# A change to a kernel

A Trainium2 kernel in Tile. Each change is traced through the code before it is run; then its result is given, and at the end why.

## The inputs

From the reference program:

~~~python
D_MODEL = 1024
BATCH = 1
SEQ = 256
DEPTH = 2
HEAD_DIM = 64
N_HEADS = 4
BRANCH_WIDTH = N_HEADS * HEAD_DIM
N_BRANCHES = 4
Q_BLOCK = 128
RMS_EPS = 1e-6
DSW_PATTERNS = ((128, 1), (512, 4), (2048, 16))
MLA_Q_RANK = 192
MLA_KV_RANK = 128
MLA_NOPE_DIM = 64
MLA_ROPE_DIM = 32
MLA_V_DIM = 64
ROPE_THETA = 10000.0
NSA_CMP_BLOCK = 32
NSA_CMP_STRIDE = 16
NSA_CMP_HIDDEN = 128
NSA_SEL_BLOCK = 64
NSA_TOP_N = 16
NSA_WINDOW = 512
NSA_KV_DIM = 64
NSA_FORCE_SCORE = 1e9
N_ALIBI_HEADS = 8
D_IN = sum(w for _, w in IN_SPLITS)
N_MIXERS = 2
N_ATTN_LAYERS = (DEPTH + 1) // 2
N_RWKV_LAYERS = DEPTH // 2
DA_HEADS = 8
DA_HEAD_DIM = D_MODEL // (2 * DA_HEADS)
DA_QBLOCK = 128
RMS_EPS_2 = 1e-5
RW_HEAD = 64
RW_HEADS = D_MODEL // RW_HEAD
RW_DECAY_LORA = max(32, int(round(1.8 * D_MODEL ** 0.5 / 32)) * 32)
RW_AAA_LORA = max(32, int(round(1.8 * D_MODEL ** 0.5 / 32)) * 32)
RW_MV_LORA = max(32, int(round(1.3 * D_MODEL ** 0.5 / 32)) * 32)
RW_GN_EPS = 64e-5
MOE_GROUPS = 4
def setup_inputs(seed=0):
    out = dict(first_inputs(seed))
    for name, value in second_inputs(seed + 1).items():
        if name != "x":
            out[name + "_2"] = value
    return out
def setup_inputs(seed=0):
    import zlib
    import numpy as np
    out = dict(_drawn_inputs(seed))
    spreads = {}
    factors = {'mla_q_norm': 7.563,
     'mla_kv_norm': 4.418,
     'nsa_b1': 8.0,
     'nsa_b2': 6.786,
     'b_merge': 8.0,
     'attn_subln_g_2': 6.259,
     'rw_w1_2': 8.0,
     'rw_w2_2': 8.0,
     'rw_a0_2': 5.66,
     'rw_k_k_2': 8.0,
     'rw_k_a_2': 7.034,
     'rw_lnx_g_2': 22.492,
     'rw_lnx_b_2': 24.318,
     'moe_rg_b_2': 8.0,
     'moe_re_b_2': 8.0}
    for name, (base, spread) in spreads.items():
        noise = np.random.default_rng([zlib.crc32(name.encode()), seed]).standard_normal(out[name].shape)
        drawn = base * np.exp(spread * noise) if base else spread * noise
        out[name] = __import__('jax').numpy.asarray(drawn.astype(out[name].dtype))
    for name, factor in factors.items():
        out[name] = (out[name] * factor).astype(out[name].dtype)
    return out
~~~

## The kernel

This version passes the check below. Parts that the changes do not touch are left out, as marked.

~~~python
import math
from contextlib import ExitStack
import numpy as np
import concourse.bass as bass
import concourse.tile as tile
from concourse import mybir
F32 = mybir.dt.float32
F32R = mybir.dt.float32r
I32 = mybir.dt.int32
AF = mybir.ActivationFunctionType
OP = mybir.AluOpType
AX = mybir.AxisListType
PSUM = bass.MemoryType.PSUM
D = 1024
S = 256
NEG = 1.0e30
SPLITS = (
    ("a_q", 256), ("a_k", 256), ("a_v", 256), ("a_gate", 256),
    ("b_cq", 192), ("b_ckv", 128), ("b_kpe", 32), ("b_gate", 256),
    ("c_q", 256), ("c_kc", 64), ("c_vc", 64), ("c_ks", 64),
    ("c_vs", 64), ("c_kw", 64), ("c_vw", 64), ("c_g", 12),
    ("c_gate", 256),
    ("d_q", 256), ("d_k", 256), ("d_v", 256), ("d_gate", 256),
)
def _kn(w):
    k, n = w.shape
    return w.reshape(k // 128, 128, n).transpose(1, 0, 2)
def _col(v):
    return np.ascontiguousarray(v.reshape(-1, 128).T)
# ... lines 30 to 35 left out
NAMES_A = ["q0", "k0", "v0", "v1", "q1", "k1", "q2", "k2", "v2", "v3", "q3", "k3", *_four("wo")]
NAMES_R = ("lw0", "lw1", *_four("v"), *_four("r"), "lg2", *_four("k"), *_four("wo"))
BASE_A = 2 * len(NAMES1)
BASE_R = BASE_A + len(NAMES_A)
def _block1_layer(inp, l):
# ... lines 41 to 70 left out
    def put(name, a):
        vec[:a.shape[0], V1[name]:V1[name] + a.shape[1]] = a
# ... lines 73 to 81 left out
    put("pos", np.tile(inp["nsa_pos"][l].transpose(2, 0, 1).reshape(64, 64), (2, 1)))
    return ch, vec
NR_A, NR_B, NR_C = 6, (7, 7), (4, 4)
WB, WB_R = 3, 2
C1 = {}
FMB = 7
DBG = None
# ... lines 89 to 94 left out
    def add(name, a):
        nonlocal off
        a = np.ascontiguousarray(a, np.float32).reshape(128, -1)
        C1[name] = (off, a.shape[1])
        blocks.append(a)
        off += a.shape[1]
# ... lines 101 to 130 left out
COLS = ("fng", "ln1_g0", "ln1_b0", "ln2_g0", "ln2_b0", "ln1_g1", "ln1_b1")
ROWS = ("fng", "ln1_g0", "ln1_b0", "ln2_g0", "ln2_b0", "ln1_g1", "ln1_b1", "ln2_g1", "ln2_b1", "lnx_g", "lnx_b")
# ... lines 133 to 150 left out
def _tables3():
    blocks, off = [], 0
    def add(name, a):
        nonlocal off
        a = np.ascontiguousarray(a, np.float32).reshape(128, -1)
        C3[name] = (off, a.shape[1])
        blocks.append(a)
        off += a.shape[1]
    s, t = np.arange(128)[:, None] % 64, np.arange(64)[None, :]
    same = np.arange(128)[:, None] // 64 == np.arange(128)[None] // 64
# ... lines 161 to 166 left out
    add("jt1", np.tile(join(1)[:64].T, (2, 1)))
# ... lines 168 to 176 left out
def _attn_layer(inp):
    w = inp["attn_w_qkv_2"][0]
    wo = inp["attn_w_o_2"][0]
    un = lambda w, j: _kn(w[:, 256 * j:256 * j + 256]).reshape(128, 2048)
    ws = {"q": w[:, :D], "k": w[:, D:2 * D], "v": w[:, 2 * D:]}
    ch = {f"{n}{i}": un(a, i) for n, a in ws.items() for i in range(4)}
    ch |= {f"wo{i}": _kn(wo[256 * i:256 * i + 256]).reshape(128, 2048) for i in range(4)}
    return [ch[n] for n in NAMES_A]
NSTAT = 4
NCH, NLIVE, NFRONT, KAHEAD, NZ = 3, 3, 14, 3, 2
NBIG = 3
C2 = {}
SHIFT = 1024.0
def _tables2():
    blocks, off = [], 0
    def add(name, a):
        nonlocal off
        a = np.ascontiguousarray(a, np.float32).reshape(128, -1)
        C2[name] = (off, a.shape[1])
        blocks.append(a)
        off += a.shape[1]
# ... lines 198 to 204 left out
    add("bonc", np.tile(bon, 4)[:, None])
    add("natc", np.tile(31.0 - np.arange(32), 4)[:, None])
# ... lines 207 to 212 left out
def layout(inp):
# ... lines 214 to 226 left out
    vec2[:, 0:8] = _col(np.tile(inp["attn_subln_g_2"][0], 8))
# ... lines 228 to 256 left out
class K:
    def __init__(self, ctx, tc, A):
        self.tc, self.nc, self.A = tc, tc.nc, A
        nc = self.nc
        pool = lambda name, bufs, **k: ctx.enter_context(tc.tile_pool(name=name, bufs=bufs, **k))
        self.cst = pool("cst", 1)
        self.ring = pool("ring", NR_A)
# ... lines 264 to 268 left out
        self.nhalf = self.cst.tile([128, 16], F32, name="nhalf")
        nc.vector.memset(self.nhalf, -0.5)
    def dbg(self, name, ap):
        if DBG is None:
            return
        shape = list(ap.shape)
        d = self.nc.dram_tensor("dbg_" + name, shape, F32, kind="ExternalOutput").ap()
        DBG.append("dbg_" + name)
        self.nc.sync.dma_start(d, ap)
    def tab(self, name):
        o, n = C1[name]
        return self.tabt[:, o:o + n]
    def pst(self, shape, dtype, name, tag, bufs=None):
        tag = self.pstags.get(tag, tag)
        return self.ps.tile(shape, dtype, name=name, tag=tag, bufs=self.psbufs[tag])
    def use_psum(self, pool, bufs, tags={}):
        self.ps, self.psbufs, self.pstags = pool, bufs, tags
    def mm_ps(self, tag="mm"):
        return self.pst([128, 2, 256], F32, name="mm", tag=tag)
    def row(self, pool, name, tag="row", c=slice(0, D)):
        n = c.stop - c.start
        t = pool.tile([128, n], F32, name="row", tag=tag, bufs={"u": 1}.get(tag[0], 2))
        i = ROWS.index(name)
        self.nc.sync.dma_start(t, self.A["rows"][i:i + 1, c].to_broadcast([128, n]))
        return t
    def col(self, name):
        i = 96 + 8 * COLS.index(name)
        return self.vec2[:, i:i + 8]
    def ln_stats(self, pool, u, n):
        nc = self.nc
        V = nc.vector
        st = pool.tile([128, 2, D // n, 6], F32, name="lnst", tag="lnst")
        def stats(i, ts=(0, 1)):
            for t in ts:
                h, c = divmod(n * i, 512)
                V.bn_stats(st[:, t, i, :], u[t][h][:, c:c + n])
        def end(x, final=None, late=False):
            mv = pool.tile([128, 2, 2], F32, name="lnmv", tag="lnmv")
            nb = pool.tile([128, 2], F32, name="lnnb", tag="lnnb")
            r = pool.tile([128, 2], F32, name="lnr", tag="lnr")
# ... lines 309 to 340 left out
    def skip(self, acc, x, start):
        for t in range(2):
            for h in range(2):
                self.nc.tensor.matmul(acc[t][h], self.alpha, x[:, t, 512 * h:512 * h + 512], start=start, stop=False,
                                      skip_group_check=True)
    def turn(self, x, out, tag):
        nc = self.nc
        for k2 in range(4):
            ps = self.mm_ps(tag)
            for j in range(2):
                for t in range(2):
                    f = 128 * (2 * k2 + j)
                    nc.tensor.transpose(ps[:, j, 128 * t:128 * t + 128], x[:, t, f:f + 128], self.ident)
            for j in range(2):
                self.rescale(out(2 * k2 + j), ps[:, j], 2 * k2 + j, j)
    def rescale(self, out, src, kk, vector):
        nc = self.nc
        if self.aff is None:
            (nc.vector.tensor_copy if vector else nc.scalar.copy)(out, src)
            return
        g, b = (self.col(n)[:, kk:kk + 1] for n in self.aff)
        if vector:
            nc.vector.tensor_scalar(out, src, g, b, op0=OP.mult, op1=OP.add)
        else:
            nc.scalar.activation(out, src, AF.Identity, scale=g, bias=b)
    def affine(self, x, rows, engine):
        if self.aff is None:
            return
        g, b = rows(self.aff)
        for t in range(2):
            engine.tensor_mul(x[:, t], x[:, t], g)
            engine.tensor_add(x[:, t], x[:, t], b)
    def load(self, i):
        w = self.ring.tile([128, 2048], F32, name="w", tag="w")
        self.nc.sync.dma_start(w, self.A["wd"][i])
        return w
    def split(self, pool, src, n, tag, bufs, shape=None):
        nc = self.nc
        hi = pool.tile([128, n], F32R, name=tag + "h", tag=tag + "h", bufs=bufs)
        lo = pool.tile([128, n], F32R, name=tag + "l", tag=tag + "l", bufs=bufs)
        v = (lambda a: a) if shape is None else (lambda a: a.rearrange("p (k n) -> p k n", k=shape))
        nc.scalar.copy(v(hi), src)
        nc.vector.tensor_sub(v(lo), src, v(hi.bitcast(F32)))
        return hi, lo
    def parts_w(self, pool, w):
        return [lambda h=h: self.split(pool, w[:, 1024 * h:1024 * h + 1024], 1024, "w", self.wb) for h in range(2)]
# ... lines 387 to 389 left out
        def reach(p):
            while len(order) <= p and len(start) < len(names):
                n, mk = seq[len(start)]
                start[n] = len(order)
                order.extend(mk())
        def part(p):
            reach(p + self.wb - 1)
            for i in range(p, min(p + self.wb, len(order))):
                if i not in made:
                    made[i] = order[i]()
            return made[p]
        def unit(name):
            i = names.index(name)
            while name not in start:
                reach(len(order))
            p = start[name]
            reach(len(order))
            n = (start[names[i + 1]] if i + 1 < len(names) else len(order)) - p
            return (part(p + q) for q in range(n))
        return unit
    def mm3(self, out, st, mv, start, stop):
        nc = self.nc
        (sh, sl), (mh, ml) = st, mv
        nc.tensor.matmul(out, sh, mh, start=start, stop=False, skip_group_check=True)
        nc.tensor.matmul(out, sh, ml, start=False, stop=False, skip_group_check=True)
        nc.tensor.matmul(out, sl, mh, start=False, stop=stop, skip_group_check=True)
    def fm(self, ps, w, hT):
        hh, hl = hT
        for i, (wh, wl) in enumerate(w):
            wh, wl = (a.rearrange("p (k n) -> p k n", n=256) for a in (wh, wl))
            for j in range(2):
                c = slice(128 * j, 128 * j + 128)
                for kk in range(4):
                    k = 4 * i + kk
                    self.mm3(ps[:, j, :], (wh[:, kk, c], wl[:, kk, c]), (hh[:, k, :], hl[:, k, :]),
                             k == 0 and j == 0, k == 7)
    def tm(self, ps, w, hT):
        hh, hl = hT
        for i, (wh, wl) in enumerate(w):
            wh, wl = (a.rearrange("p (k n) -> p k n", n=256) for a in (wh, wl))
            for t in range(2):
                c = slice(128 * t, 128 * t + 128)
                for kk in range(4):
                    k = 4 * i + kk
                    self.mm3(ps[:, t, :], (hh[:, k, c], hl[:, k, c]), (wh[:, kk, :], wl[:, kk, :]),
                             k == 0 and t == 0, k == 7)
    def rstd(self, pool, ss, n, eps, cnt):
        nc = self.nc
        v = pool.tile([128, 16], F32, name="rsv", tag="rsv", bufs=4)
        r = pool.tile([128, 16], F32, name="rsr", tag="rsr", bufs=4)
        nc.vector.tensor_scalar(v[:, :cnt], ss, 1.0 / n, eps, op0=OP.mult, op1=OP.add)
        nc.gpsimd.tensor_tensor(r[:, :cnt], v[:, :cnt], self.nhalf[:, :cnt], op=OP.pow)
        return r[:, :cnt]
    def sumsq(self, junk, x, out):
        self.nc.scalar.activation(junk, x, AF.Square, accum_out=out)
    def split_T(self, pool, src, g, name, bufs=1):
        nc = self.nc
        hi = pool.tile([128, 8, 256], F32R, name=name + "h", tag=name + "h", bufs=bufs)
        lo = pool.tile([128, 8, 256], F32R, name=name + "l", tag=name + "l", bufs=bufs)
# ... lines 449 to 465 left out
def softmax_unit(k, pool, sp, strip, gate, norm=True):
    nc = k.nc
    sb = pool.tile([128, 384], F32, name="sb", tag="sb", bufs=3)
    st = pool.tile([128, 8], F32, name="sst", tag="sst", bufs=4)
# ... lines 470 to 484 left out
def transpose_p(k, pool, p, bufs=2):
    nc = k.nc
    ps = k.pst([128, 512], F32, name="ptp", tag="t")
    nc.tensor.transpose(ps[:, 0:128], p[:, 256:384], k.ident)
    nc.tensor.transpose(ps[:, 128:256], p[:, 0:128], k.ident)
    nc.tensor.transpose(ps[:, 256:384], p[:, 128:256], k.ident)
    pt = pool.tile([128, 384], F32, name="pt", tag="pt", bufs=bufs)
    nc.scalar.copy(pt, ps[:, :384])
    return pt
def scores(k, qT, kT):
    nc = k.nc
    sp = k.pst([128, 384], F32, name="sp", tag="s")
    nc.tensor.matmul(sp[:, 0:256], qT[:, 128:256], kT, start=True, stop=True)
    nc.tensor.matmul(sp[:, 256:384], qT[:, 0:128], kT[:, 0:128], start=True, stop=True)
    return sp
def pv(k, o, v0, v1, pt, start=True, stop=True):
    nc = k.nc
    nc.tensor.matmul(o, v0, pt[:, 0:256], start=start, stop=False, skip_group_check=not start)
    nc.tensor.matmul(o[:, 128:256], v1, pt[:, 256:384], start=False, stop=stop, skip_group_check=not start)
def block1_layer(k, P, l, x):
    nc, tc = k.nc, k.tc
    if True:
# ... lines 507 to 509 left out
        hbm = P.tile([128, 32], F32, name="hbm")
        nc.vector.tensor_scalar(hbm, v("bm", 32), 0.5, None, op0=OP.mult)
        ss = P.tile([128, 2], F32, name="ss")
        xs = P.tile([128, 2, D], F32, name="xs", tag="xs")
# ... lines 514 to 522 left out
        def mg(i, j):
            def make():
                if j == 0:
                    brs[i] = ld(f"br{i}")
                m = k.parts_w(P, ld(f"mg{i}{j}"))
                b = brs[i].rearrange("p (k n) -> p k n", k=2)[:, :, 256 * j:256 * j + 256]
                return m + [lambda: k.split(P, b, 512, "b", 2, 2)]
            return f"mg{i}{j}", make
# ... lines 531 to 538 left out
        def fm_unit(c, name, scale=None):
            ps = k.mm_ps()
            k.fm(ps, unit(c), hT)
            o = P.tile([128, 2, 256], F32, name=name, tag="fm", bufs=FMB)
            if scale is None:
                nc.scalar.copy(o, ps)
            else:
                nc.scalar.activation(o, ps, AF.Copy, scale=scale)
            return o
        def tm_unit(c):
            ps = k.mm_ps()
            k.tm(ps, unit(c), hT)
            return ps
# ... lines 552 to 554 left out
        bst = P.tile([128, 8], F32, name="bst")
        gc = P.tile([128, 2, 12], F32, name="gc")
        kpr = P.tile([128, 2, 32], F32, name="kpr")
        rc = tb("ropec").rearrange("p (t e) -> p t e", t=2)
        rs = tb("ropes").rearrange("p (t e) -> p t e", t=2)
        cqn = P.tile([128, 2, 192], F32, name="cqn")
# ... lines 561 to 567 left out
        kp2 = P.tile([128, 2, 32], F32, name="kp2")
# ... lines 569 to 574 left out
        cv = P.tile([128, 2, 128], F32, name="cv")
        nc.scalar.copy(cv, t2[:, :, 0:128])
        ckvn = P.tile([128, 2, 128], F32, name="ckvn")
# ... lines 578 to 583 left out
        av = P.tile([128, 2, 256], F32, name="av", tag="fm", bufs=FMB)
        nc.scalar.copy(av, avp)
        ys = {}
        def attend(i, o_ps):
            o = P.tile([128, 2, 256], F32, name=f"o{i}", tag="oy", bufs=2)
            nc.vector.tensor_copy(o, o_ps)
            ys[i] = o
            k.dbg(f"o{l}{i}", o)
        def o_tile():
            return k.pst([128, 2, 256], F32, name="o", tag="o")
        yT = {}
        mg = P.tile([128, 8, 256], F32, name="mg", tag="xs")
        def gate(i):
            ps = k.mm_ps()
            k.fm(ps, unit("g" + "abcd"[i]), hT)
            sg = P.tile([128, 2, 256], F32, name="sg", tag="g", bufs=3)
# ... lines 600 to 603 left out
            yh = P.tile([128, 2, 256], F32R, name=f"yh{i}", tag="yh", bufs=3)
            yl = P.tile([128, 2, 256], F32R, name=f"yl{i}", tag="yl", bufs=3)
# ... lines 606 to 608 left out
        def merge(i):
            for u4 in range(4):
# ... lines 611 to 620 left out
                tg = P.tile([128, 2, 256], F32, name="tg", tag="g", bufs=3)
# ... lines 622 to 643 left out
        cqT = P.tile([128, 2, 256], F32, name="cqT", tag="fm", bufs=FMB)
# ... lines 645 to 650 left out
        ckT = P.tile([128, 256], F32, name="ckT")
        nc.vector.tensor_scalar(ckT, cT[:, 0, :], v("kvn", 1), None, op0=OP.mult)
        bk = [P.tile([128, 2, 256], F32, name=f"bk{i}", tag="fm", bufs=FMB) for i in range(2)]
# ... lines 654 to 656 left out
        qs = P.tile([128, 2, 4, 96], F32, name="qs")
        q2 = P.tile([128, 4, 32], F32, name="q2")
# ... lines 659 to 672 left out
        bq = [P.tile([128, 2, 256], F32, name=f"bq{i}", tag="fm", bufs=FMB) for i in range(2)]
# ... lines 674 to 688 left out
        bv = P.tile([128, 2, 256], F32, name="bv", tag="fm", bufs=FMB)
# ... lines 690 to 703 left out
        cks = P.tile([128, 2, 256], F32, name="cks", tag="fm", bufs=FMB)
# ... lines 705 to 709 left out
        crh = P.tile([128, 2, 16, 15], F32, name="crh", tag="fm", bufs=FMB)
# ... lines 711 to 722 left out
        u = P.tile([128, 2, 16], F32, name="cu")
        u3 = P.tile([128, 2, 16], F32, name="cu3")
# ... lines 725 to 737 left out
        kcm = P.tile([128, 32], F32, name="kcm")
        vcm = P.tile([128, 4, 32], F32, name="vcm")
# ... lines 740 to 746 left out
        vblk = P.tile([128, 4, 64], F32, name="vblk")
# ... lines 748 to 756 left out
        scb = P.tile([128, 2, 4, 32], F32, name="scb")
        cst = P.tile([128, 2, 8], F32, name="cst")
# ... lines 759 to 777 left out
        cpt = P.tile([128, 256], F32, name="cpt")
# ... lines 779 to 783 left out
        for h in range(4):
            j, b = h // 2, 64 * (h % 2)
            for w in range(2):
                sp = scores(k, cq[b:b + 64, j, :], cks[b:b + 64, w, :])
                gt = P.tile([128, 2], F32, name="gt", bufs=2)
# ... lines 789 to 800 left out
        dv = P.tile([128, 2, 256], F32, name="dv", tag="fm", bufs=FMB)
# ... lines 802 to 804 left out
        for h2 in range(2):
            de = P.tile([128, 2, 384], F32, name="de", tag="de", bufs=2)
# ... lines 807 to 816 left out
            for h in (2 * h2, 2 * h2 + 1):
# ... lines 818 to 829 left out
                at = P.tile([128, 384], F32, name="at", tag="pt", bufs=2)
# ... lines 831 to 839 left out
        mh = P.tile([128, 8, 256], F32R, name="mh", tag="hTh")
        ml = P.tile([128, 8, 256], F32R, name="ml", tag="hTl")
# ... lines 842 to 850 left out
def final_norm(k, P, x):
    nc = k.nc
    ss = P.tile([128, 2], F32, name="fss")
    xs = P.tile([128, D], F32, name="fjunk")
    for t in range(2):
        k.sumsq(xs, x[:, t, :], ss[:, t:t + 1])
    r = k.rstd(P, ss, D, 1e-6, 2)
    nc.scalar.activation(x[:, 0, :], x[:, 0, :], AF.Copy, scale=r[:, 0:1])
    nc.vector.tensor_scalar(x[:, 1, :], x[:, 1, :], r[:, 1:2], None, op0=OP.mult)
    k.aff = "fng"
ALPHA = 4.0 ** 0.25
def attn_layer(k, P, x):
    nc = k.nc
    causal = P.tile([128, 256], F32, name="causal")
    o, n = C1["causal"]
    nc.scalar.dma_start(causal, k.A["tab"][:, o:o + n])
    lam = P.tile([128, 4, 64], F32, name="lam")
    nc.scalar.dma_start(lam, k.A["lam"][0:1, :].to_broadcast([128, 256]).rearrange("p (a b) -> p a b", a=4))
    lj = P.tile([128, 64], F32, name="lj")
    ls = P.tile([128, 4], F32, name="ls")
# ... lines 871 to 877 left out
    sub = P.tile([128, 8], F32, name="sub")
# ... lines 879 to 885 left out
    ojunk = P.tile([128, 128], F32, name="ojunk")
# ... lines 887 to 912 left out
    for i in range(4):
        ps = k.mm_ps()
        k.fm(ps, unit(f"q{i}"), xT)
        q = P.tile([128, 2, 256], F32, name="q", tag="fm", bufs=6)
# ... lines 917 to 919 left out
        kk = P.tile([128, 2, 256], F32, name="kk", tag="fm", bufs=6)
        nc.scalar.copy(kk, ps)
        if i % 2 == 0:
            for h in range(2):
                ps = k.mm_ps()
                k.tm(ps, unit(f"v{i + h}"), xT)
                v = P.tile([128, 2, 256], F32, name="v", tag="v", bufs=3)
# ... lines 927 to 929 left out
        o = P.tile([128, 2, 256], F32, name="os", tag="os", bufs=4)
        oss = P.tile([128, 2, 2], F32, name="oss", tag="oss", bufs=4)
# ... lines 932 to 955 left out
    oT = [P.tile([128, 8, 256], F32R, name="oT", tag="xT" + n) for n in "hl"]
# ... lines 957 to 960 left out
def plan():
    big = list(range(NSTAT, NSTAT + NBIG))
    mid = list(range(NSTAT + NBIG, 32))
    groups = [[(r, 64) for r in range(NSTAT)]]
    while big or mid:
        if big and len(groups) % 2:
            groups.append([(mid.pop(0), 64), (mid.pop(0), 64), (big.pop(0), 128)])
        else:
            groups.append([(mid.pop(0), 64) for _ in range(min(4, len(mid)) - (len(mid) == 5))])
    return groups
class Moe:
    def __init__(self, k, P, l, x):
        self.k, self.P, self.l, self.x = k, P, l, x
        self.nload = 0
        self.rings = [(k.ring2, "w2", NR_B[l]), (k.ring, "w", NR_A), (P, "w3", NR_C[l])]
        self.w = {}
    def slot(self):
        n = self.nload % sum(r[2] for r in self.rings)
        self.nload += 1
        for pool, tag, bufs in self.rings:
            if n < bufs:
                return pool.tile([128, 2048], F32, name="w", tag=tag, bufs=bufs)
            n -= bufs
    def unit(self, src):
        w = self.slot()
        self.k.nc.sync.dma_start(w, src)
        return w
    def rows(self, names):
        w, out = self.slot(), []
        for i, n in enumerate(names):
            j = ROWS.index(n)
            out.append(w[:, D * i:D * i + D])
            self.k.nc.sync.dma_start(out[-1], self.k.A["rows"][j:j + 1].to_broadcast([128, D]))
        return out
    def load(self, r, e):
        we = self.k.A["we"]
        if isinstance(e, int):
            self.w[r] = [self.unit(we[self.l, e, j]) for j in range(6)]
        else:
            self.w[r] = [self.unit(we[self.l, bass.ds(e, 1), j].rearrange("o p n -> (o p) n")) for j in range(6)]
    def tab(self, name):
        o, n = C2[name]
        return self.t2[:, o:o + n]
    def route(self):
# ... lines 1005 to 1009 left out
        ones = self.ones = P.tile([128, 128], F32, name="ones")
        nc.gpsimd.memset(ones, 1.0)
        one_r, before = (P.tile([128, 128], F32R, name=n) for n in ("oner", "bef"))
        nc.gpsimd.tensor_copy(one_r, ones)
        nc.gpsimd.tensor_copy(before, tb("before"))
        xT = P.tile([128, 8, 256], F32, name="xT", tag="xg", bufs=2)
# ... lines 1016 to 1023 left out
        lT = P.tile([128, 512], F32, name="lT", tag="a")[:, 0:256]
# ... lines 1025 to 1028 left out
        V = nc.vector
        sm = lambda name, *sh: P.tile([128, *sh], F32, name=name)
        bc = lambda a, n: a[:, :, None].to_broadcast([128, 2, n])
        wb = lambda name, n: tb(name)[:, None, :].to_broadcast([128, 2, n])
        def first(dst, e, mx, n, wname, tmp, tmx):
            V.tensor_tensor(tmp, e, bc(mx, n), op=OP.is_equal)
            V.tensor_mul(tmp, tmp, wb(wname, n))
            V.tensor_reduce(tmx, tmp, axis=AX.X, op=OP.max)
            V.tensor_tensor(dst, tmp, bc(tmx, n), op=OP.is_equal)
# ... lines 1038 to 1072 left out
        M, G = P.tile([128, 2, 4, 8], F32R, name="M"), sm("G", 2, 4, 8)
# ... lines 1074 to 1095 left out
    def route2(self):
# ... lines 1097 to 1102 left out
        q = P.tile([32, 2, 32], F32, name="rkt")
        c = P.tile([32, 1], F32, name="rkc")
        V.scalar_tensor_tensor(q[:, 0], self.cnt[0:32, 0:32], 32.0, tb("bonr")[0:32], op0=OP.mult, op1=OP.add)
        V.scalar_tensor_tensor(c, self.cnt[0:32, 32:33], 32.0, tb("bonc")[0:32], op0=OP.mult, op1=OP.add)
        self.pgT = P.tile([128, 2, 256], F32, name="pgT")
        V.tensor_copy(self.pgT[0:32], ptp[0:32])
        self.pm = P.tile([32, 32], F32, name="pm")
        R, self.ordi = self.rank(q[:, 0], c, q[:, 1], self.pm, "s")
        self.posR, self.GR = R[:, 0:2], R[:, 2:4]
    def rank(self, row, col, tmp, pm, n):
        k, P, nc = self.k, self.P, self.k.nc
        V, tb = nc.vector, self.tab
        c = P.tile([32, 1], F32, name="rko" + n)
# ... lines 1116 to 1120 left out
        oi = P.tile([32, 32], I32, name="oi" + n)
# ... lines 1122 to 1126 left out
        R = P.tile([128, 4, 32], F32, name="pR" + n)
        V.tensor_copy(R, rp)
        return R, oi
    def excess(self):
        k, P, nc = self.k, self.P, self.k.nc
        V, tb = nc.vector, self.tab
        t = P.tile([32, 32], F32, name="ext")
        self.exc = P.tile([32, 2], F32, name="exc")
# ... lines 1135 to 1140 left out
        self.mxi = P.tile([128, 1], I32, name="mxi")
        V.tensor_copy(self.mxi, ps[:, 0:1])
    def onehot(self, C, pos, dst):
        for t in range(2):
            self.k.nc.vector.tensor_scalar(dst[:, t], self.tab("slot")[:, 0:C], pos[:, t], None, op0=OP.is_equal)
    def slots(self, C, pos, G):
        k, P, nc = self.k, self.P, self.k.nc
        o = P.tile([128, 2, 128], F32, name="o2", tag="o2")
# ... lines 1149 to 1156 left out
        oT = P.tile([128, 256], F32R, name="ohT", tag="ohT", bufs=2)
        nc.scalar.copy(oT, ps[:, 0:256])
        gs = P.tile([128, 1], F32, name="gs", tag="gs", bufs=3)
# ... lines 1160 to 1174 left out
    def xg_tile(self):
        return self.P.tile([128, 8, 256], F32, name="xg", tag="xg", bufs=2)
    def expert(self, C, xg, w, fill, before=lambda: None):
        k, P, nc = self.k, self.P, self.k.nc
        V = nc.vector
        n = 128 // C
        W = 512 // n
# ... lines 1182 to 1195 left out
        a = P.tile([128, 512], F32, name="a", tag="a", bufs=1)[:, 0:W]
# ... lines 1197 to 1203 left out
        aT = P.tile([128, 512], F32, name="aT", tag="aT", bufs=1)
# ... lines 1205 to 1220 left out
    def scaled(self, y, gs):
        k, P, nc = self.k, self.P, self.k.nc
        out = []
        for p in y:
            yh = P.tile([128, 512], F32R, name="yh", tag="yh", bufs=1)
            yl = P.tile([128, 512], F32R, name="yl", tag="yl", bufs=1)
            nc.scalar.activation(yh, p, AF.Copy, scale=gs)
            nc.vector.scalar_tensor_tensor(yl, p, gs, yh.bitcast(F32), op0=OP.mult, op1=OP.subtract)
            out.append((yh, yl))
        return out
    def combine(self, oT, ys, first, last):
        nc = self.k.nc
        for u in range(2):
            (yh, yl), r = (ys[u], slice(0, 128)) if len(ys) == 2 else (ys[0], slice(64 * u, 64 * u + 64))
            for t in range(2):
                o = self.acc[t][u]
                tt = oT[r, 128 * t:128 * t + 128]
                nc.tensor.matmul(o, tt, yh[r], start=first, stop=False, skip_group_check=True)
                nc.tensor.matmul(o, tt, yl[r], start=False, stop=last, skip_group_check=True)
    def overflow(self):
        k, P, nc = self.k, self.P, self.k.nc
        V, tb = nc.vector, self.tab
        key, row = (P.tile([32, n], F32, name="ov" + str(n)) for n in (1, 64))
        V.scalar_tensor_tensor(key, self.exc[:, 0:1], 32.0, tb("natc")[0:32], op0=OP.mult, op1=OP.add)
        ps = k.pst([128, 32], F32, name="ovr", tag="mm")
        nc.tensor.matmul(ps[0:32], key.to_broadcast([32, 32]), k.ident[0:32, 0:32], start=True, stop=True)
        V.tensor_copy(row[:, 0:32], ps[0:32])
        pm = P.tile([32, 32], F32, name="ovp")
        R, oi = self.rank(row[:, 0:32], key, row[:, 32:64], pm, "o")
        cp = k.pst([128, 32], F32, name="ovc", tag="mm")
        nc.tensor.matmul(cp, self.exc[:, 1:2].to_broadcast([32, 128]), pm, start=True, stop=True)
        pos = P.tile([128, 2, 32], F32, name="ovs")
        V.tensor_sub(pos, R[:, 0:2], cp[:, None, :].to_broadcast([128, 2, 32]))
        for r in range(7):
            e = nc.values_load(oi[0:1, r:r + 1], engines=[mybir.EngineType.SP], min_val=0, max_val=31,
                               skip_runtime_bounds_check_because="an order of 32 experts holds 0 to 31")
            self.load("o", e)
            for part in range(2 if r < 2 else 1):
                if part:
                    V.tensor_scalar(pos[:, :, r], pos[:, :, r], -128.0, None, op0=OP.add)
                oh = P.tile([128, 2, 256], F32R, name="oh", tag="oh", bufs=2)[:, :, 0:128]
                self.onehot(128, pos[:, :, r:r + 1], oh)
                oT, gs = self.slots(128, pos[:, :, r:r + 1], R[:, 2:4, r:r + 1])
                xg = self.xg_tile()
                for _ in self.gather(xg, oh, 128):
                    pass
                y = self.expert(128, xg[:, :, 0:128], self.w["o"], lambda i: None)
                self.combine(oT, self.scaled(y, gs), False, True)
    def run(self, out=None):
        k, P, x, nc, l = self.k, self.P, self.x, self.k.nc, self.l
        for r in range(NSTAT):
            self.load(r, r)
        self.xh = P.tile([128, 2, D], F32R, name="xh")
        self.xl = P.tile([128, 2, D], F32R, name="xl")
        self.route()
        self.acc = [[k.pst([128, 512], F32, name=f"acc{t}{u}", tag=f"acc{t}{u}") for u in range(2)] for t in range(2)]
        groups = plan()
        got = {}
        def prep(i):
            oh = P.tile([128, 2, 256], F32R, name="oh", tag="oh", bufs=2)
            xg = self.xg_tile()
            w = 0
            for r, C in groups[i]:
                pos = self.posm if r < NSTAT else self.posR
                self.onehot(C, pos[:, :, r:r + 1], oh[:, :, w:w + C])
                got[r] = xg[:, :, w:w + C]
                w += C
            yield from self.gather(xg, oh, w)
        pre = prep(0)
        next(pre)
        self.route2()
        seq = [(i, r, C) for i, g in enumerate(groups) for r, C in g]
        metas, pend = {}, []
        def meta(n):
            if n < len(seq) and seq[n][1] in got:
                r = seq[n][1]
                pos = self.posm if r < NSTAT else self.posR
                metas[n] = self.slots(seq[n][2], pos[:, :, r:r + 1], (self.Gf if r < NSTAT else self.GR)[:, :, r:r + 1])
        meta(0)
        nxt = iter(())
        with k.tc.manual_schedule(engines={mybir.EngineType.PE}):
            for n, (i, r, C) in enumerate(seq):
                if r >= NSTAT:
                    e = nc.values_load(self.ordi[0:1, r:r + 1], engines=[mybir.EngineType.SP], min_val=0, max_val=31,
                                       skip_runtime_bounds_check_because="an order of 32 experts holds 0 to 31")
                    self.load(r, e)
                if n == 20:
                    k.affine(x, self.rows, nc.gpsimd)
                first, last = r == groups[i][0][0], r == groups[i][-1][0]
                if first and i + 1 < len(groups):
                    nxt = prep(i + 1)
                def fill(j):
                    if j == 0:
                        while pend:
                            pend.pop(0)()
                        for _ in range(1 if len(groups[i]) == 4 else 2):
                            next(nxt, None)
                        if n == 4:
                            self.excess()
                    else:
                        if last:
                            for _ in nxt:
                                pass
                            if i + 2 == len(groups):
                                pend.append(lambda: k.skip(self.acc, x, False))
                        meta(n + 1)
                y = self.expert(C, got[r], self.w[r], fill, lambda: next(pre, None))
                oT, gs = metas[n]
                ys = self.scaled(y, gs)
                pend.append(lambda oT=oT, ys=ys, n=n: self.combine(oT, ys, n == 0, n == len(seq) - 1))
            pend.pop()()
        others, self.rings = self.rings, self.rings[1:2]
        if out is not None:
            g, b = self.rows((f"ln2_g{l}", f"ln2_b{l}"))
        self.rings = others[::2]
        mxv = nc.values_load(self.mxi[0:1, 0:1], min_val=0, max_val=512,
                             skip_runtime_bounds_check_because="there are 512 assignments")
        with k.tc.If(mxv > 0):
            self.overflow()
        stats, end = k.ln_stats(P, self.acc, 512)
        end(x, out and (g, b, out), True)
        k.aff = f"ln2_g{l}", f"ln2_b{l}"
def weave(tile, ks, finish, out, kTs, oT, make):
    now, live, done = 0.0, [], set()
    n = dict(t=0, k=0, f=0, o=0)
    def start(rank, kind, f):
        live.append([rank, kind, n[kind], f(n[kind]), now, 0])
        n[kind] += 1
    while n["o"] < 4 or live:
        kinds = [g[1] for g in live]
        if n["k"] < 4 and "k" not in kinds and 2 * n["k"] - KAHEAD < n["t"]:
            start(100 + n["k"], "k", ks)
        if n["t"] < 8 and n["t"] // 2 in kTs and kinds.count("t") < NLIVE and \
                all(g[5] >= NFRONT for g in live if g[1] == "t"):
            start(10 * n["t"], "t", tile)
        if len(kTs) == 4 and not oT:
            oT.extend(make(i) for i in "hl")
        if oT and n["f"] < 4 and "f" not in kinds and {("t", 2 * n["f"]), ("t", 2 * n["f"] + 1)} <= done:
            start(20 * n["f"] + 15, "f", finish)
        if n["o"] < 4 and "o" not in kinds and n["t"] == 8 and ("f", n["o"]) in done and \
                all(g[2] == 7 and g[5] >= NFRONT for g in live if g[1] == "t"):
            start(90 + n["o"], "o", out)
        ready = [g for g in live if g[4] <= now]
        g = min(ready, key=lambda g: g[0]) if ready else min(live, key=lambda g: (g[4], g[0]))
        now = max(now, g[4])
        try:
            pe, wait = next(g[3])
            now += pe + 0.1
            g[4], g[5] = now + wait, g[5] + 1
        except StopIteration:
            live.remove(g)
            done.add((g[1], g[2]))
def rwkv_layer(k, P, x, then):
    nc = k.nc
    chain = ExitStack()
    Q = chain.enter_context(k.tc.tile_pool(name="chain", bufs=1, reuse_waits="tile"))
    V, T, ACT, G = nc.vector, nc.tensor, nc.scalar, nc.gpsimd
    t3 = P.tile([128, k.A["tab3"].shape[1]], F32, name="t3")
    nc.sync.dma_start(t3, k.A["tab3"])
    def tb(name):
        o, n = C3[name]
        return t3[:, o:o + n]
    vec = k.vec2
    v2 = lambda name, j, i=0: vec[:, V2[name] + 8 * i + j:V2[name] + 8 * i + j + 1]
    hw0 = P.tile([128, 16], F32, name="hw0")
    V.tensor_scalar(hw0, vec[:, V2["w0"]:V2["w0"] + 16], 0.5, None, op0=OP.mult)
    ld = lambda n: k.load(BASE_R + NAMES_R.index(n))
    unit = k.units([(n, lambda n=n: k.parts_w(P, ld(n))) for n in NAMES_R if n[0] != "l"])
    xT = [Q.tile([128, 2, 256], F32, name=f"xT{h}", tag="Gr" if h < NCH else "BK", bufs=NCH) for h in range(4)]
    k.turn(x, lambda kk: xT[kk // 2][:, kk % 2], "f")
    k.affine(x, lambda names: [k.row(P, n, tag="uv" + i) for n, i in zip(names, "01")], G)
    xx = P.tile([128, 8, 256], F32, name="xx", tag="xx")
    for h in range(4):
        q = slice(2 * h, 2 * h + 2)
        V.tensor_scalar(xx[:, q, 0:1], xT[h][:, :, 0:1], -1.0, None, op0=OP.mult)
        (G if h == 2 else V).tensor_sub(xx[:, q, 1:256], xT[h][:, :, 0:255], xT[h][:, :, 1:256])
    def mix(i, out_tag):
        m = P.tile([128, 8, 256], F32, name="mix", tag=out_tag)
        for kk in range(8):
            V.scalar_tensor_tensor(m[:, kk, :], xx[:, kk, :], v2("mu", kk, i), xT[kk // 2][:, kk % 2, :], op0=OP.mult, op1=OP.add)
        return m
    def mix_split(i, swap=False):
        hi = P.tile([128, 8, 256], F32R, name="mh", tag="hTh")
        lo = P.tile([128, 8, 256], F32R, name="ml", tag="hTl")
        for kk in range(8):
            m = P.tile([128, 256], F32, name="mx", tag="mx", bufs=2)
            V.scalar_tensor_tensor(m, xx[:, kk, :], v2("mu", kk, i), xT[kk // 2][:, kk % 2, :], op0=OP.mult, op1=OP.add)
            if swap:
                d = lambda a: a[:, kk, :].rearrange("p (t e n) -> p t e n", t=2, e=2)
                s4 = m.rearrange("p (t e n) -> p t e n", t=2, e=2)
                for e in range(2):
                    ACT.copy(d(hi)[:, :, 1 - e, :], s4[:, :, e, :])
                    V.tensor_sub(d(lo)[:, :, 1 - e, :], s4[:, :, e, :], d(hi)[:, :, 1 - e, :].bitcast(F32))
            else:
                ACT.copy(hi[:, kk, :], m)
                V.tensor_sub(lo[:, kk, :], m, hi[:, kk, :].bitcast(F32))
        return hi, lo
    lw, lw1 = ld("lw0"), ld("lw1")
    xw, xa = mix(3, "hTh"), mix(4, "hTl")
    hp = k.pst([128, 256], F32, name="hp", tag="f")
    for kk in range(8):
        T.matmul(hp[0:64], lw[:, 64 * kk:64 * kk + 64], xw[:, kk, :], start=(kk == 0), stop=(kk == 7))
        T.matmul(hp[64:128], lw[:, 512 + 64 * kk:576 + 64 * kk], xa[:, kk, :], start=(kk == 0), stop=(kk == 7))
    hid = P.tile([128, 2, 256], F32, name="hid")
    G.memset(hid, 0.0)
    ACT.activation(hid[0:64, 0], hp[0:64], AF.Tanh)
    V.tensor_copy(hid[64:128, 1], hp[64:128])
    wa2 = lw[:, 1024:2048]
    xg = mix(5, "hTh")
    gp = k.mm_ps("f")
    for kk in range(8):
        o = 160 * kk
        T.matmul(gp[:, 0, :], lw1[:, o:o + 128], xg[:, kk, :], start=(kk == 0), stop=(kk == 7))
# ... lines 1434 to 1436 left out
    gh = P.tile([128, 2, 256], F32, name="gh")
# ... lines 1438 to 1441 left out
    UV = [P.tile([128, D], F32, name=f"uv{c}") for c in range(4)]
# ... lines 1443 to 1451 left out
    rT = P.tile([128, 8, 256], F32, name="rT", tag="rT")
# ... lines 1453 to 1459 left out
    ysw = P.tile([128, 2, D], F32, name="ysw", tag="xx")
    srk = P.tile([128, 2, 16], F32, name="srk")
    Tt = lambda n, sh, bufs=1: Q.tile(sh, F32, name=n, tag=n, bufs=bufs)
    q4 = lambda a: a.rearrange("p (t e n) -> p t e n", t=2, e=2)
    b4 = lambda a: a.rearrange("p t (b n) -> p t b n", b=4)
    def tile(j):
        zt = f"z{j % NZ}"
        K = kTs[j // 2][:, j % 2, :]
# ... lines 1468 to 1526 left out
        at = Tt("lw_", [128, 256])
# ... lines 1528 to 1532 left out
        AT = Tt("AT", [128, 2, 128])
        ACT.copy(AT, tp[:, 0:256].rearrange("p (t n) -> p t n", t=2))
        yield 0.4, 0.0
        BK = Tt("BK", [128, 4, 128], NCH)
# ... lines 1537 to 1547 left out
        AD = Tt("AD", [128, 4, 128], 2)
# ... lines 1549 to 1597 left out
        ZT = Tt("ZT", [128, 4, 64], NCH)
# ... lines 1599 to 1611 left out
        S = None
        for c in range(4):
# ... lines 1614 to 1629 left out
            if c < 3:
                T.matmul(sp, BK[:, c, :], UV[c][:, f], start=False, stop=True, skip_group_check=True)
                Sn = Q.tile([128, 128], F32, name="S", tag="S", bufs=4)
                G.memset(Sn, 0.0)
                for h in range(2):
# ... lines 1635 to 1638 left out
                    else:
                        sd = Q.tile([128, 64], F32, name="sd", tag="sd", bufs=2)
                        G.tensor_scalar(sd[hs], S[hs, hs], dl, None, op0=OP.mult)
                        V.scalar_tensor_tensor(Sn[hs, hs], sp[hs, hs], dl, sd[hs], op0=OP.mult, op1=OP.add)
                S = Sn
                yield 1.0, 0.9
    def finish(u4):
        c = slice(256 * u4, 256 * u4 + 256)
        y = ysw[:, :, c].rearrange("p t (h n) -> p t h n", h=4)
        st = P.tile([128, 3, 8], F32, name="gst", tag="gst", bufs=2)
        s3 = lambda i: st[:, i].rearrange("p (t h) -> p t h", t=2)
        tmp = P.tile([128, 2, 4, 64], F32, name="gtmp", tag="gtmp")
# ... lines 1651 to 1677 left out
        for jj in range(2):
# ... lines 1679 to 1687 left out
            m = P.tile([128, 256], F32, name="mx", tag="mx", bufs=2)
# ... lines 1689 to 1694 left out
    def ks(u4):
# ... lines 1696 to 1703 left out
                    q = 4 * i + kk
                    k.mm3(ps[:, j, :], (wh[:, kk, c], wl[:, kk, c]), (hh[:, q, :], hl[:, q, :]), q == 0 and j == 0, q == 7)
                    if kk % 2 == 1:
                        yield 0.65, 0.0
        kT = P.tile([128, 2, 256], F32, name="kT", tag="kT", bufs=2)
        ACT.copy(kT, ps)
        kTs[u4] = kT
    acc = []
    def out(u4):
        if not acc:
            acc.extend([k.pst([128, 512], F32, name="acc", tag="f" if t else "z0") for h in range(2)] for t in range(2))
            k.skip(acc, x, True)
        w = list(unit(f"wo{u4}"))
        for i, t, h in [(i, t, h) for i in range(2) for t in range(2) for h in range(2)] if u4 < 3 else \
                [(i, t, h) for t in range(2) for h in range(2) for i in range(2)]:
            kk, c, f = 2 * u4 + i, slice(128 * t, 128 * t + 128), slice(512 * h, 512 * h + 512)
            k.mm3(acc[t][h], (oT[0][:, kk, c], oT[1][:, kk, c]), (w[i][0][:, f], w[i][1][:, f]), False, kk == 7)
            yield 0.65, 0.0
    oT = []
    weave(tile, ks, finish, out, kTs, oT, lambda i: P.tile([128, 8, 256], F32R, name="oT" + i, tag="hT" + i))
    chain.close()
    then()
    stats, end = k.ln_stats(P, acc, 512)
    end(x, late=True)
    k.aff = "ln1_g1", "ln1_b1"
PS_R = {"mm": 1, "f": 2, "u": 1, "z0": 2, "z1": 2}
PS_A = {"mm": 3, "t": 2, "s": 2, "o": 1}
PS_M = {"mm": 4, "acc00": 1, "acc01": 1, "acc10": 1, "acc11": 1}
def program(tc, A, out, start="l0", stop="out"):
    with ExitStack() as ctx:
        k = K(ctx, tc, A)
        nc = k.nc
        x = k.res.tile([128, 2, D], F32, name="x", tag="x")
        nc.sync.dma_start(x, A["x"])
        order = ["l0", "l1", "fin", "attn", "moe0", "rwkv", "moe1"]
        run = order[order.index(start):]
        if stop in order:
            run = run[:run.index(stop) + 1]
        idn = k.cst.tile([128, 128], F32, name="idn")
        nc.scalar.dma_start(idn, A["tab"][:, 0:128])
        k.ident = idn
        k.alpha = k.cst.tile([128, 128], F32, name="alpha")
        nc.gpsimd.tensor_scalar(k.alpha, idn, ALPHA, None, op0=OP.mult)
        if "moe0" in run or "moe1" in run:
            k.t2 = k.cst.tile([128, A["tab2"].shape[1]], F32, name="t2")
            nc.scalar.dma_start(k.t2, A["tab2"])
            k.rw = k.cst.tile([128, 578], F32, name="rw")
            nc.scalar.dma_start(k.rw, A["rw"])
        k.vec2 = k.cst.tile([128, A["vec2"].shape[1]], F32, name="vec2")
        nc.scalar.dma_start(k.vec2, A["vec2"])
        with tc.tile_pool(name="psA", bufs=1, space=PSUM, reuse_waits="tile") as ps:
            k.use_psum(ps, PS_A)
            if "l0" in run or "l1" in run:
                with tc.tile_pool(name="b1c", bufs=1) as c1, tc.tile_pool(name="b1", bufs=1) as P:
                    k.tabt = c1.tile([128, A["tab"].shape[1]], F32, name="tab")
                    nc.sync.dma_start(k.tabt, A["tab"])
                    k.vec1 = c1.tile([128, 2 * NV1], F32, name="vec1")
                    nc.sync.dma_start(k.vec1, A["vec1"])
                    for l in range(2):
                        if f"l{l}" in run:
                            block1_layer(k, P, l, x)
            if "fin" in run:
                with tc.tile_pool(name="fin", bufs=1) as P:
                    final_norm(k, P, x)
            ring2 = ctx.enter_context(ExitStack())
            def open_ring2():
                k.ring2 = ring2.enter_context(tc.tile_pool(name="ring2", bufs=1, side="right", reuse_waits="tile"))
            if "attn" in run:
                open_ring2()
                with tc.tile_pool(name="attn", bufs=1, reuse_waits="tile") as P:
                    attn_layer(k, P, x)
            elif "moe0" in run:
                open_ring2()
        for l in range(2):
            if l == 1 and "rwkv" in run:
                with tc.tile_pool(name="psR", bufs=1, space=PSUM, reuse_waits="tile") as ps, tc.tile_pool(name="rwkv", bufs=1, reuse_waits="tile") as P:
                    k.use_psum(ps, PS_R, {"t": "mm"})
                    k.wb = WB_R
                    rwkv_layer(k, P, x, open_ring2 if "moe1" in run else lambda: None)
            elif l == 1 and "moe1" in run:
                open_ring2()
            if f"moe{l}" in run:
                with tc.tile_pool(name=f"psM{l}", bufs=1, space=PSUM, reuse_waits="tile") as ps, tc.tile_pool(name=f"moe{l}", bufs=1, reuse_waits="tile") as P:
                    k.use_psum(ps, PS_M, {"t": "mm"})
                    Moe(k, P, l, x).run(out if l == 1 and stop == "out" else None)
                ring2.close()
        if stop != "out":
            with tc.tile_pool(name="end", bufs=1) as P:
                k.affine(x, lambda names: [k.row(P, n) for n in names], nc.vector)
            nc.sync.dma_start(out, x)
def kernel(**inputs):
    import concourse.bacc as bacc
    from concourse.bass_utils import run_bass_kernel_spmd
    arrays = layout(inputs)
    nc = bacc.Bacc("TRN2", target_bir_lowering=False, num_devices=1)
    aps = {n: nc.dram_tensor("in_" + n, a.shape, mybir.dt.from_np(a.dtype), kind="ExternalInput").ap()
           for n, a in arrays.items()}
    out = nc.dram_tensor("out", (S, D), F32, kind="ExternalOutput").ap()
    with tile.TileContext(nc) as tc:
        program(tc, aps, out.rearrange("(t p) d -> p t d", t=2))
    r = run_bass_kernel_spmd(nc, [{"in_" + n: a for n, a in arrays.items()}], core_ids=[0])
    return r.results[0]["out"].reshape(1, S, D)
~~~

## The check

Each version is built for the chip and then run in the instruction-level simulator with its race detector on. The run must end, and the outputs must be finite and agree with the reference within bounds. A version can fail by a data race, a semaphore race, a deadlock, NaN or inf, wrong values, a read of memory that it has not written, or a refusal by the build. The simulator fills memory that was never written with NaN and refuses most reads of bytes that still belong to an earlier tile. Tile gives a tile its slot at its first write; tiles of one tag take their slots in the order in which the code first writes them, while other ready work may be reordered; a deadlock over slots is found when the kernel is built. The race detector takes semaphore waits and drains, with what follows from them, as order. Queue order serves between TensorE's matmuls and transposes, except in the row-tile case below; on another engine it does not order a compute instruction's write after an earlier compute instruction's read, whatever the distance. It also counts as data races, when nothing orders them, two engines on one PSUM bank and 32-partition quadrant, reads included; two matmuls from different row tiles of one tiling mode into one bank and quadrant; and two Pool instructions in which different Q7 cores both read or both write the same 16 partitions, the cores being counted from each operand's start partition. A wait on an engine's compute instruction covers its earlier compute instructions. Most reads of SBUF or PSUM bytes last written under another tensor's name are refused, padding included.

## Change 1, to the kernel above

~~~diff
--- before.py
+++ after.py
@@ -1329,10 +1329,9 @@
                 ys = self.scaled(y, gs)
                 pend.append(lambda oT=oT, ys=ys, n=n: self.combine(oT, ys, n == 0, n == len(seq) - 1))
             pend.pop()()
-        others, self.rings = self.rings, self.rings[1:2]
+        self.rings = self.rings[1:2]
         if out is not None:
             g, b = self.rows((f"ln2_g{l}", f"ln2_b{l}"))
-        self.rings = others[::2]
         mxv = nc.values_load(self.mxi[0:1, 0:1], min_val=0, max_val=512,
                              skip_runtime_bounds_check_because="there are 512 assignments")
         with k.tc.If(mxv > 0):
@@ -1799,7 +1798,7 @@
     aps = {n: nc.dram_tensor("in_" + n, a.shape, mybir.dt.from_np(a.dtype), kind="ExternalInput").ap()
            for n, a in arrays.items()}
     out = nc.dram_tensor("out", (S, D), F32, kind="ExternalOutput").ap()
-    with tile.TileContext(nc) as tc:
+    with tile.TileContext(nc, schedule_with_timeline_sim=True) as tc:
         program(tc, aps, out.rearrange("(t p) d -> p t d", t=2))
     r = run_bass_kernel_spmd(nc, [{"in_" + n: a for n, a in arrays.items()}], core_ids=[0])
     return r.results[0]["out"].reshape(1, S, D)
~~~

### Trace

1. The diff, hunk by hunk.
- Hunk 1, first edit: `others` is dropped and `self.rings = self.rings[1:2]` remains, which leaves the single ring `(k.ring, "w", NR_A)`, tag "w", 6 slots of [128, 2048] fp32.
- Hunk 1, second edit: `self.rings = others[::2]` is removed. `overflow()` used to draw weights from "w2" (`NR_B[l]` = 7) and "w3" (`NR_C[l]` = 4), 11 slots. It now draws from "w".
- Hunk 2: `schedule_with_timeline_sim=True` is passed to `TileContext`. It touches no tile, shape or index.

2. Who takes slots of "w" after the change. `slot()` computes `n = self.nload % sum(r[2] for r in self.rings)`, now `% 6`. Then `n < bufs` always holds, and every call returns `pool.tile([128, 2048], F32, name="w", tag="w", bufs=6)`. The value of `nload` no longer selects a ring.

3. Layer 0, `out is None`. `rows` is not called, so nothing from this layer holds "w" at `with k.tc.If(mxv > 0)`. The earlier "w" tiles are read by `expert` in the main loop, before the block.
- Inside, each trip runs `self.load("o", e)`: `[self.unit(...) for j in range(6)]`, six tiles.
- Trip r = 0 takes all 6 slots. Both parts (`range(2 if r < 2 else 1)`) read `self.w["o"]` through `expert`.
- Trip r = 1 takes each slot as r = 0's readers finish. Those readers need `xg`, `oh` and PSUM "mm", none of which depend on trip 1's loads.
- Trips r = 3 and r = 6 have one part and follow the same pattern. Six live tiles fit six slots exactly, so layer 0 closes without a cycle, provided no other tile of `k.ring` lives across the block.

4. Layer 1, `out` set (`run(out if l == 1 and stop == "out" else None)`, with `stop="out"` by default). `g, b = self.rows(...)` runs `w, out = self.slot(), []`: one tile of "w". It is written by two DMAs into `w[:, 0:1024]` and `w[:, 1024:2048]`, before the `If` in code order. This is the first write, so the tile holds its slot from here. Its reader is `end(x, out and (g, b, out), True)`, after the `If` block, with statistics taken over `self.acc`. Five slots of "w" remain for the whole block.

5. Can trip r = 0 run on five slots? Units j = 0 to 4 take the five free slots, in write order after the rows tile. Unit j = 5 needs a release. The candidates are:
- The rows tile. It is released after `end` applies g and b. That follows the statistics of `self.acc`, which `overflow` writes through `self.combine(oT, self.scaled(y, gs), False, True)`, and `y` needs all of the expert's weights.
- One of units 0 to 4, once its last reader has finished.

6. The second candidate, by hand. For r = 0 the loop `for part in range(2 ...)` calls `self.expert(128, xg[:, :, 0:128], self.w["o"], ...)` twice on the same list, so the last reader of units 0 to 4 lies in part 1. The body of `expert` is partly left out, so which unit feeds which matmul is not printed. A printed tile is `aT = P.tile([128, 512], F32, name="aT", tag="aT", bufs=1)`, with one slot.
- Part 1's `aT` is first written after part 0's `aT` is released.
- Part 0's `aT` is held until the output matmuls that consume it complete, and those wait for unit 5 if it is one of their weights.
- Part 1's early matmuls may run ahead. If they are the last readers of some unit among 0 to 4, that slot could come free before part 0 finishes.

7. Does that way out exist? Part 1's first matmuls need its `xg` (tag "xg", bufs=2) and `oh` (bufs=2); both have a second slot. They also need PSUM tiles, with `PS_M` giving "mm" 4 slots shared with "t". At C = 128, `n = 1` and `W = 512`, so each [128, 512] fp32 tile takes one bank. `scaled` and `combine` handle `len(ys) == 2`: part 0's `y` is two such tiles, and they stay unfinished while their weights are missing. Two banks at most remain for part 1's `slots`, `gather` and hidden products. These are also written later in tag order, after part 0's `y`. Part 1's evacuation writes `a` (tag "a", bufs=1) and then `aT`. The way out is therefore narrow: part 1's "mm" tiles queue behind part 0's output tiles, and a `y` tile would block them all if it were first written only with unit 5. The deciding lines of `expert`, `gather` and `slots` are left out. The printed lines show seven tiles of "w" whose lifetimes overlap (rows plus six units read in both parts) against six slots.

8. Does the runtime branch matter? A deadlock over slots is found at build, so the value of `mxv` does not enter.

9. Hunk 2. The Trainium skill does not say what this option does. Under any ordering of ready work, tiles of one tag are first written in code order, so the rows tile still precedes unit 0. Space does not grow, and no operand or instruction is new.

10. Weighing. Layer 0 fits exactly. In layer 1 the rows tile pins one of six slots until after `overflow`, while r = 0 reads six units in two passes: unit 5 waits on a slot, the slot waits on part 1 or `end`, and these wait on part 0. The remaining doubt is the run-ahead of step 7 and the unknown option. The slot cycle should be met first, at build, and the forecast is a deadlock.

Verdict before the run: it deadlocks (chance of passing: 17 in 100).

### Result

The version deadlocked.

~~~text
DeadlockException: Deadlock detected!
Tile w_18467 (needed by I-18437, BassTileConditionalBlock from kernel.py::1337) is waiting for a slot of tag 'w' (without tag= or offset=, a tile's tag is its name) of pool 'ring' (bufs=6); only 1 of that tag's slots is held (by w_18427), but this control-flow block can't start until as many are free as its body uses.
If the tiles on a line above must be live at the same time, raise bufs= for their tag or give some of them another tag.
  line 1801, in kernel: with tile.TileContext(nc, schedule_with_timeline_sim=True) as tc:
~~~

## Trying a fix

Steps 4 and 10 found it: w_18427 is likely the rows tile, the one slot held out of bufs=6. The message corrects step 5: the block at line 1337 cannot even start, since its body needs all six. The rows tile must sit outside "w"; "w2" is idle there.

~~~diff
--- before.py
+++ after.py
@@ -1330,7 +1330,8 @@
                 pend.append(lambda oT=oT, ys=ys, n=n: self.combine(oT, ys, n == 0, n == len(seq) - 1))
             pend.pop()()
-        self.rings = self.rings[1:2]
+        overflow_rings, self.rings = self.rings[1:2], self.rings[:1]
         if out is not None:
             g, b = self.rows((f"ln2_g{l}", f"ln2_b{l}"))
+        self.rings = overflow_rings
         mxv = nc.values_load(self.mxi[0:1, 0:1], min_val=0, max_val=512,
                              skip_runtime_bounds_check_because="there are 512 assignments")
~~~

The rows tile takes one of the seven slots of "w2", which no longer serves `overflow`, so all six slots of "w" can be free when the block starts. `end` still reads the rows before `ring2.close()`, and no space is added. Layer 0 already asks for six of six without a rows tile. The remaining risk is a later fault under the scheduling option, in the little code that follows the block. A pass is likely. Chance of passing: 87 in 100.

The patched version passed the check.

The run confirms that with the rows tile in "w2" the block over "w" builds and the outputs pass; the patched version was not run on a chip. The patch changes only the tag of the rows tile, so that tile was the one that held the slot, and moving it removes the fault. It gives up drawing the rows tile from "w"; the tile takes one slot of "w2" instead. By the printed code the four slots of "w3" would be another place, which no run tried. The scheduling option stays in, though no run tested it alone.

## Why change 1 failed

As the build's message puts it, this control-flow block starts only when as many slots of "w" are free as its body uses. A tile of that tag written before the block, not used in it and read after it by work that depends on the block therefore counts against the body. Before the change, `self.rings = others[::2]` protected these lines: it sent the block's loads to "w2" and "w3", away from the rows tile.

On a chip. The build stops while the instructions are being ordered, so no program exists and nothing reaches a chip.

The trace in hindsight. Step 4 decided it: the rows tile holds one of six "w" slots across the `If`. Step 5 is false where it lets units j = 0 to 4 take the five free slots and only unit j = 5 wait: the block had not started. Step 2 holds only after the cut of `self.rings`: in the main loop `slot()` still takes `% 17` over three rings. Step 3's "`rows` is not called" holds only for the call just before the `If`; `k.affine(x, self.rows, nc.gpsimd)` also calls it at `n == 20` when `k.aff` is set, but that tile's readers come before the block.

Steps 5 to 7 argued from releases inside the block and rested on left-out lines of `expert`, `gather` and `slots`. The rule acts at block entry, so the run-ahead of part 1 cannot help, and that doubt is closed. Step 10's chain through unit 5 and part 0 is false as the mechanism.

Step 3's proviso is met: the patched version runs `overflow` on "w" in both layers and builds. Step 10's doubt about the option is settled for the patched version, which keeps the option and passes.

To carry over. When a change alters the tag of tiles in the body of a control-flow block, the tag of a tile that lives across its start, or the `bufs` of such a tag, list every tile of that tag first written before the block, not used in it and last used after it by work that depends on the block, and check that `bufs` minus those still covers the slots the body uses, since otherwise the block does not start.
